# A change to a kernel

A Trainium2 kernel in Tile. Each change is traced through the code before it is run; then its result is given, and at the end why.

## The inputs

From the reference program:

~~~python
D_MODEL = 1024
BATCH = 1
SEQ = 1024
DEPTH = 1
N_META = 16
CHUNK = 128
PAD = CHUNK - N_META
CONF_WIDTH = D_MODEL
CONF_KERNEL = 31
SSM_INNER = 2 * D_MODEL
SSM_HEAD_DIM = 64
SSM_HEADS = SSM_INNER // SSM_HEAD_DIM
SSM_GROUPS = 4
SSM_STATE = 128
SSM_CONV = 7
XBC_WIDTH = SSM_INNER + 2 * SSM_GROUPS * SSM_STATE
N_BRANCHES = 2
N_EXPERTS = 16
CAPACITY_FACTOR = 2
EXPERT_FF = 2 * D_MODEL
OFF_CONF = 0
OFF_Z = OFF_CONF + 2 * CONF_WIDTH
OFF_XBC = OFF_Z + SSM_INNER
OFF_DT = OFF_XBC + XBC_WIDTH
OFF_GATE = OFF_DT + 2 * SSM_HEADS
IN_WIDTH = OFF_GATE + N_BRANCHES * D_MODEL
EPS = 1e-6
kernel_name = "hybrid_conformer_ssd_ecmoe_encoder"
_drawn_inputs = setup_inputs
def setup_inputs(seed: int = 0) -> dict:
    key = jax.random.key(seed)
    ks = jax.random.split(key, 24)
    f32 = jnp.float32
    nrm = lambda k, shape, scale: jax.random.normal(k, shape, f32) * scale
    gain = lambda k, shape: 1.0 + 0.02 * jax.random.normal(k, shape, f32)
    L = DEPTH
    dt0 = jnp.exp(jax.random.uniform(ks[10], (L, 2, SSM_HEADS), f32, np.log(1e-3), np.log(1e-1)))
    dt_bias = dt0 + jnp.log(-jnp.expm1(-dt0))
    a_log = jnp.log(jax.random.uniform(ks[11], (L, 2, SSM_HEADS), f32, 1.0, 16.0))
    return {
        "x": jax.random.normal(ks[0], (BATCH, SEQ, D_MODEL), f32),
        "meta_tokens": nrm(ks[1], (N_META, D_MODEL), 1.0),
        "w_norm_mix": gain(ks[2], (L, D_MODEL)),
        "w_in": nrm(ks[3], (L, D_MODEL, IN_WIDTH), D_MODEL ** -0.5),
        "w_conf_dw": nrm(ks[4], (L, CONF_KERNEL, CONF_WIDTH), CONF_KERNEL ** -0.5),
        "b_conf_dw": nrm(ks[5], (L, CONF_WIDTH), 0.02),
        "conf_ln_g": gain(ks[6], (L, CONF_WIDTH)),
        "conf_ln_b": nrm(ks[7], (L, CONF_WIDTH), 0.02),
        "w_conf_out": nrm(ks[8], (L, CONF_WIDTH, D_MODEL), CONF_WIDTH ** -0.5),
        "w_ssm_conv": nrm(ks[9], (L, SSM_CONV, XBC_WIDTH), SSM_CONV ** -0.5),
        "b_ssm_conv": nrm(ks[12], (L, XBC_WIDTH), 0.02),
        "ssm_dt_bias": dt_bias,
        "ssm_a_log": a_log,
        "ssm_d": gain(ks[13], (L, SSM_HEADS)),
        "w_ssm_norm": gain(ks[14], (L, SSM_INNER)),
        "w_ssm_out": nrm(ks[15], (L, SSM_INNER, D_MODEL), SSM_INNER ** -0.5),
        "w_out": nrm(ks[16], (L, D_MODEL, D_MODEL), D_MODEL ** -0.5),
        "w_norm_ffn": gain(ks[17], (L, D_MODEL)),
        "w_router": nrm(ks[18], (L, D_MODEL, N_EXPERTS), D_MODEL ** -0.5),
        "w_exp_gate": nrm(ks[19], (L, N_EXPERTS, D_MODEL, EXPERT_FF), D_MODEL ** -0.5),
        "w_exp_up": nrm(ks[20], (L, N_EXPERTS, D_MODEL, EXPERT_FF), D_MODEL ** -0.5),
        "w_exp_down": nrm(ks[21], (L, N_EXPERTS, EXPERT_FF, D_MODEL), EXPERT_FF ** -0.5),
        "w_norm_final": gain(ks[22], (D_MODEL,)),
    }
def setup_inputs(seed=0):
    import zlib
    import numpy as np
    out = dict(_drawn_inputs(seed))
    spreads = {}
    factors = {'w_norm_mix': 2.868,
     'b_conf_dw': 4.038,
     'conf_ln_g': 5.467,
     'conf_ln_b': 7.576,
     'b_ssm_conv': 3.067,
     'ssm_d': 124.592,
     'w_ssm_norm': 4.429,
     'w_norm_ffn': 4.205,
     'w_norm_final': 22.52}
    for name, (base, spread) in spreads.items():
        noise = np.random.default_rng([zlib.crc32(name.encode()), seed]).standard_normal(out[name].shape)
        drawn = base * np.exp(spread * noise) if base else spread * noise
        out[name] = __import__('jax').numpy.asarray(drawn.astype(out[name].dtype))
    for name, factor in factors.items():
        out[name] = (out[name] * factor).astype(out[name].dtype)
    return out
~~~

## The kernel

This version passes the check below.

~~~python
from contextlib import ExitStack
import concourse.bass as bass
import concourse.tile as tile
from concourse import mybir
from concourse._compat import with_exitstack
F32 = mybir.dt.float32
FR = mybir.dt.float32r
BF = mybir.dt.bfloat16
F16 = mybir.dt.float16
I32 = mybir.dt.int32
AF = mybir.ActivationFunctionType
OP = mybir.AluOpType
AX = mybir.AxisListType
PSUM = bass.MemoryType.PSUM
DRAM = bass.MemoryType.DRAM
P = 128
D = 1024
NMETA = 16
T = 1040
KD = 8
H = 32
GR = 4
HG = 8
NE = 16
CAP = 130
FF = 2048
EPS = 1e-6
TK = 31
TS = 7
TOK = [(0, 16)] + [(16 + 128 * i, 128) for i in range(8)]
NTT = len(TOK)
NCH = [(0, 348), (348, 346), (694, 346)]
OFF_Z, OFF_XBC, OFF_DT, OFF_GATE = 2048, 4096, 7168, 7232
@with_exitstack
def tile_block(ctx, tc, x, meta_tokens, w_norm_mix, w_in, w_conf_dw, b_conf_dw, conf_ln_g, conf_ln_b,
               w_conf_out, w_ssm_conv, b_ssm_conv, ssm_dt_bias, ssm_a_log, ssm_d, w_ssm_norm, w_ssm_out,
               w_out, w_norm_ffn, w_router, w_exp_gate, w_exp_up, w_exp_down, w_norm_final, out, dbg=None):
    nc = tc.nc
    pe, act, dve, pool = nc.tensor, nc.scalar, nc.vector, nc.gpsimd
    def dump(name, ap, dst=None):
        if dbg is not None and name in dbg:
            d = dbg[name]
            nc.sync.dma_start(d if dst is None else dst(d), ap)
    dram = ctx.enter_context(tc.tile_pool(name="dram", bufs=1, space=DRAM))
    xbc_d = dram.tile([24, P, T], F32, name="xbc_d")
    conf_d = dram.tile([KD, P, T], F32, name="conf_d")
    gate_d = dram.tile([16, P, T], F32, name="gate_d")
    yz_d = dram.tile([16, P, T], F32, name="yz_d")
    xk_d = dram.tile([NTT, P, 20 * P], F32, name="xk_d")
    cs_d = dram.tile([64, T], F32, name="cs_d")
    hn_d = dram.tile([T, 2, D], F16, name="hn_d")
    h2_d = dram.tile([T, D], F32, name="h2_d")
    consts = ctx.enter_context(tc.tile_pool(name="consts", bufs=1))
    ident = consts.tile([P, P], F32, name="ident")
    ones = consts.tile([P, P], F32, name="ones")
    tri = {k: consts.tile([P, P], F32, name=f"tri_{k}") for k in ("le", "ge", "gt", "lt")}
    pool.memset(ones, 1.0)
    def tri_mask(dst, base, sign):
        pool.affine_select(out=dst, in_=ones, compare_op=OP.is_ge, fill=0.0, base=base,
                           pattern=[[sign, P]], channel_multiplier=-sign)
    tri_mask(tri["le"], 0, 1)
    tri_mask(tri["ge"], 0, -1)
    tri_mask(tri["lt"], -1, 1)
    tri_mask(tri["gt"], -1, -1)
    dve.tensor_mul(ident, tri["le"], tri["ge"])
    eps = consts.tile([P, 1], F32, name="eps")
    dve.memset(eps, EPS)
    cp = consts.tile([P, KD, 36], F32, name="cp")
    sp = consts.tile([P, 24, 8], F32, name="sp")
    d2 = consts.tile([P, 16], F32, name="d2")
    dtb = consts.tile([64, 1], F32, name="dtb")
    aneg = consts.tile([64, 1], F32, name="aneg")
    dtw = consts.tile([P, NTT, 2, 64], F32, name="dtw")
    ncs = consts.tile([P, NTT, 64], F32, name="ncs")
    etot = consts.tile([P, NTT, 64], F32, name="etot")
    ssq = consts.tile([P, T], F32, name="ssq")
    nc.sync.dma_start(dtb, ssm_dt_bias[0].rearrange("d (h o) -> (d h) o", o=1))
    nc.sync.dma_start(aneg, ssm_a_log[0].rearrange("d (h o) -> (d h) o", o=1))
    act.activation(out=aneg, in_=aneg, func=AF.Exp)
    dve.tensor_scalar_mul(aneg, aneg, -1.0)
    pool.memset(ssq, 0.0)
    def mm3(ps, wh, wl, xh, xl, K):
        for k in range(K):
            pe.matmul(ps, wh(k), xh(k), start=(k == 0), stop=False)
            pe.matmul(ps, wh(k), xl(k), start=False, stop=False)
            pe.matmul(ps, wl(k), xh(k), start=False, stop=(k == K - 1))
    def rsqrt_mean(dst, src, n):
        act.activation(out=dst, in_=src, func=AF.Sqrt, scale=1.0 / n, bias=eps[:dst.shape[0]])
        dve.reciprocal(dst, dst)
    wstack = ctx.enter_context(ExitStack())
    wraw = wstack.enter_context(tc.tile_pool(name="wraw", bufs=3))
    wsp = wstack.enter_context(tc.tile_pool(name="wsp", bufs=2))
    mps = wstack.enter_context(tc.tile_pool(name="mps", bufs=3, space=PSUM))
    def load_w(w, col0, K, ncol=P):
        t = wraw.tile([P, KD, P], F32, name="wr")
        nc.sync.dma_start(t[:, :K, :ncol], w[:, col0:col0 + ncol].rearrange("(k p) c -> p k c", p=P))
        return t
    def split_w(raw, K=KD):
        wh = wsp.tile([P, KD, P], FR, name="wh")
        wl = wsp.tile([P, KD, P], FR, name="wl")
        r = raw[:, :K]
        act.activation(out=wh[:, :K], in_=r, func=AF.Copy)
        dve.tensor_sub(wl[:, :K], r, wh[:, :K].bitcast(F32))
        return wh, wl
    with tc.tile_pool(name="upool", bufs=1) as upool, tc.tile_pool(name="stage", bufs=2) as stage:
        def wtile(col0):
            return split_w(load_w(w_in[0], col0, KD))
        uh = upool.tile([P, KD, T], FR, name="uh")
        ul = upool.tile([P, KD, T], FR, name="ul")
        with tc.tile_pool(name="a_sb", bufs=2) as sb, tc.tile_pool(name="a_ps", bufs=4, space=PSUM) as aps:
            wmix = sb.tile([P, D], F32, name="wmix", bufs=1)
            nc.scalar.dma_start(wmix, w_norm_mix[0].partition_broadcast(P))
            xts = []
            for c, (t0, L) in enumerate(TOK):
                xt = sb.tile([P, D], F32, name="xt", bufs=4)
                eng = nc.scalar if c % 2 else nc.sync
                eng.dma_start(xt[:L], meta_tokens if c == 0 else x[0, t0 - 16:t0 - 16 + L])
                scr = sb.tile([P, D], F32, name="scr")
                ss = sb.tile([P, 1], F32, name="ss")
                act.activation(out=scr[:L], in_=xt[:L], func=AF.Square, accum_out=ss[:L])
                rsqrt_mean(ss[:L], ss[:L], D)
                dve.scalar_tensor_tensor(xt[:L], xt[:L], ss[:L], wmix[:L], op0=OP.mult, op1=OP.mult)
                for q in range(2):
                    ps = aps.tile([P, 4, P], F32, name="tp")
                    for j in range(4):
                        k = 4 * q + j
                        pe.transpose(ps[:, j, :L], xt[:L, k * P:(k + 1) * P], ident[:L, :L])
                    uu = uh[:, 4 * q:4 * q + 4, t0:t0 + L]
                    act.activation(out=uu, in_=ps[:, :, :L], func=AF.Copy)
                    dve.tensor_sub(ul[:, 4 * q:4 * q + 4, t0:t0 + L], ps[:, :, :L], uu.bitcast(F32))
            prow = sb.tile([36, D], F32, name="prow", bufs=1)
            nc.gpsimd.dma_start(prow[:TK], w_conf_dw[0])
            nc.gpsimd.dma_start(prow[31:32], b_conf_dw)
            nc.gpsimd.dma_start(prow[32:33], conf_ln_g)
            nc.gpsimd.dma_start(prow[33:34], conf_ln_b)
            nc.gpsimd.dma_start(prow[34:36], w_ssm_norm[0].rearrange("(r c) -> r c", r=2))
            srow = sb.tile([8, 3 * D], F32, name="srow", bufs=1)
            nc.gpsimd.dma_start(srow[:TS], w_ssm_conv[0])
            nc.gpsimd.dma_start(srow[7:8], b_ssm_conv)
            db = sb.tile([P, H], F32, name="db", bufs=1)
            nc.gpsimd.dma_start(db, ssm_d[0].partition_broadcast(P))
            for hh in range(2):
                dve.tensor_copy(d2[64 * hh:64 * hh + 64], db[64 * hh:64 * hh + 64, hh::2])
            ps = aps.tile([P, KD, 36], F32, name="tp")
            for j in range(KD):
                pe.transpose(ps[:, j], prow[:, j * P:(j + 1) * P], ident[:36, :36])
            dve.tensor_copy(cp, ps)
            ps = aps.tile([P, 24, 8], F32, name="tp")
            for j in range(24):
                pe.transpose(ps[:, j], srow[:, j * P:(j + 1) * P], ident[:8, :8])
            dve.tensor_copy(sp, ps)
        def proj(wsplit, t0, n):
            ps = mps.tile([P, 512], F32, name="mm")
            wh, wl = wsplit
            mm3(ps[:, :n], lambda k: wh[:, k, :], lambda k: wl[:, k, :],
                lambda k: uh[:, k, t0:t0 + n], lambda k: ul[:, k, t0:t0 + n], KD)
            return ps[:, :n]
        with tc.tile_pool(name="b1", bufs=2) as b1, tc.tile_pool(name="b1ps", bufs=2, space=PSUM) as b1ps:
            def do_dt():
                w = split_w(load_w(w_in[0], OFF_DT, KD))
                tt = [b1.tile([64, T], F32, name=f"dt{i}", bufs=1) for i in range(4)]
                v, e, s, s2 = tt
                for t0, n in NCH:
                    ps = proj(w, t0, n)
                    act.activation(out=v[:, t0:t0 + n], in_=ps[:64], func=AF.Identity, bias=dtb)
                act.activation(out=e, in_=v, func=AF.Abs)
                act.activation(out=e, in_=e, func=AF.Exp, scale=-1.0)
                dve.tensor_scalar_add(s, e, 2.0)
                dve.reciprocal(s, s)
                dve.tensor_mul(s, s, e)
                dve.tensor_mul(s2, s, s)
                dve.tensor_scalar(e, s2, 1.0 / 17, 1.0 / 15, op0=OP.mult, op1=OP.add)
                dve.tensor_mul(e, e, s2)
                for m in (13, 11, 9, 7, 5, 3):
                    dve.scalar_tensor_tensor(e, e, 1.0 / m, s2, op0=OP.add, op1=OP.mult)
                dve.scalar_tensor_tensor(e, e, 1.0, s, op0=OP.add, op1=OP.mult)
                dve.tensor_scalar_max(v, v, 0.0)
                dve.scalar_tensor_tensor(v, e, 2.0, v, op0=OP.mult, op1=OP.add)
                dump("dt", v)
                dve.tensor_scalar_mul(s, v, aneg)
                cst = b1.tile([P, NTT, 64], F32, name="cst", bufs=1)
                at = b1.tile([P, NTT, 64], F32, name="at", bufs=1)
                pool.memset(at[:, 0], 0.0)
                pool.memset(dtw[:, 0], 0.0)
                for c, (t0, L) in enumerate(TOK):
                    ps = b1ps.tile([P, 2, 64], F32, name="dtp")
                    pe.transpose(ps[:L, 0], v[:, t0:t0 + L], ident[:64, :64])
                    pe.transpose(ps[:L, 1], s[:, t0:t0 + L], ident[:64, :64])
                    act.activation(out=dtw[:L, c, 0], in_=ps[:L, 0], func=AF.Copy)
                    act.activation(out=at[:L, c], in_=ps[:L, 1], func=AF.Copy)
                def cums(lf, lb, fin):
                    for d, l in ((0, lf), (1, lb)):
                        ps = b1ps.tile([P, NTT, 32], F32, name="dtp")
                        pe.matmul(ps, l, at[:, :, 32 * d:32 * d + 32], start=True, stop=True)
                        fin(ps, slice(32 * d, 32 * d + 32))
                def fin_cs(ps, h):
                    act.activation(out=cst[:, :, h], in_=ps, func=AF.Copy)
                    dve.tensor_scalar_mul(ncs[:, :, h], ps, -1.0)
                def fin_dec(ps, h):
                    w_ = dtw[:, :, 1, h]
                    act.activation(out=w_, in_=ps, func=AF.Exp)
                    dve.tensor_mul(w_, w_, dtw[:, :, 0, h])
                def fin_tot(ps, h):
                    act.activation(out=etot[:, :, h], in_=ps, func=AF.Exp)
                cums(tri["le"], tri["ge"], fin_cs)
                cums(tri["gt"], tri["lt"], fin_dec)
                cums(ones, ones, fin_tot)
                for c, (t0, L) in enumerate(TOK):
                    ps = b1ps.tile([64, P], F32, name="dtp")
                    pe.transpose(ps[:, :L], cst[:L, c], ident[:L, :L])
                    act.activation(out=e[:, t0:t0 + L], in_=ps[:, :L], func=AF.Copy)
                nc.gpsimd.dma_start(cs_d, e)
            def do_xbc(j, w):
                pre = b1.tile([P, T + 6], F32, name="pre")
                pool.memset(pre[:, 0:3], 0.0)
                pool.memset(pre[:, T + 3:T + 6], 0.0)
                for t0, n in NCH:
                    ps = proj(w, t0, n)
                    act.activation(out=pre[:, 3 + t0:3 + t0 + n], in_=ps, func=AF.Copy)
                po = b1.tile([P, T], F32, name="po")
                act.activation(out=po, in_=pre[:, 0:T], func=AF.Identity, scale=sp[:, j, 0:1], bias=sp[:, j, 7:8])
                for m in range(1, TS):
                    dve.scalar_tensor_tensor(po, pre[:, m:m + T], sp[:, j, m:m + 1], po, op0=OP.mult, op1=OP.add)
                act.activation(out=po, in_=po, func=AF.Silu)
                nc.gpsimd.dma_start(xbc_d[j], po)
                if j < 20:
                    xt = b1.tile([P, NTT, P], F32, name="xt")
                    for c0 in (0, 1, 5):
                        cs = range(c0, min(c0 + 4, NTT)) if c0 else range(1)
                        ps = b1ps.tile([P, 4, P], F32, name="xtp")
                        for c in cs:
                            t0, L = TOK[c]
                            pe.transpose(ps[:L, c - c0], po[:, t0:t0 + L], ident)
                        L = TOK[c0][1]
                        act.activation(out=xt[:L, c0:c0 + len(cs)], in_=ps[:L, :len(cs)], func=AF.Copy)
                    cols = slice(j * P, j * P + P)
                    nc.gpsimd.dma_start(xk_d[0, :NMETA, cols], xt[:NMETA, 0])
                    nc.gpsimd.dma_start(xk_d[1:, :, cols].rearrange("c p n -> p c n"), xt[:, 1:])
            def do_conf(j, wa, wg):
                ci = b1.tile([P, T + 30], F32, name="ci")
                pool.memset(ci[:, 0:15], 0.0)
                pool.memset(ci[:, T + 15:T + 30], 0.0)
                for t0, n in NCH:
                    pg = proj(wg, t0, n)
                    sg = b1.tile([P, 348], F32, name="sg")
                    act.activation(out=sg[:, :n], in_=pg, func=AF.Sigmoid)
                    pa = proj(wa, t0, n)
                    dve.tensor_mul(ci[:, 15 + t0:15 + t0 + n], pa, sg[:, :n])
                co = b1.tile([P, T], F32, name="co")
                act.activation(out=co, in_=ci[:, 0:T], func=AF.Identity, scale=cp[:, j, 0:1], bias=cp[:, j, 31:32])
                for m in range(1, TK):
                    dve.scalar_tensor_tensor(co, ci[:, m:m + T], cp[:, j, m:m + 1], co, op0=OP.mult, op1=OP.add)
                nc.gpsimd.dma_start(conf_d[j], co)
            do_dt()
            for i in range(8):
                do_conf(i, wtile(i * P), wtile(D + i * P))
                for j in range(3 * i, 3 * i + 3):
                    do_xbc(j, wtile(OFF_XBC + j * P))
        dump("xbc", xbc_d)
        dump("conf", conf_d)
        with tc.tile_pool(name="s1", bufs=1) as s1, tc.tile_pool(name="s2", bufs=2) as s2, \
                tc.tile_pool(name="sps", bufs=1, space=PSUM) as sps:
            def gate_tile(j):
                w = wtile(OFF_GATE + j * P)
                st = stage.tile([P, T], F32, name="st")
                for t0, n in NCH:
                    ps = proj(w, t0, n)
                    act.activation(out=st[:, t0:t0 + n], in_=ps, func=AF.Sigmoid)
                nc.gpsimd.dma_start(gate_d[j], st)
            def z_tile(j, y):
                w = wtile(OFF_Z + j * P)
                st = stage.tile([P, T], F32, name="st")
                for t0, n in NCH:
                    ps = proj(w, t0, n)
                    act.activation(out=st[:, t0:t0 + n], in_=ps, func=AF.Silu)
                dve.tensor_mul(st, st, y)
                nc.gpsimd.dma_start(yz_d[j], st)
                sq = stage.tile([P, T], F32, name="sq", bufs=1)
                act.activation(out=sq, in_=st, func=AF.Square)
                pool.tensor_add(ssq, ssq, sq)
            fill = [(gate_tile, j, None) for j in range(16)]
            def filler():
                if fill:
                    f, j, y = fill.pop(0)
                    f(j) if y is None else f(j, y)
            def group(g):
                h0 = HG * g
                xs = [s1.tile([P, T], F32, name=f"xs{i}") for i in range(4)]
                Bt = s1.tile([P, T], F32, name="Bt")
                Ct = s1.tile([P, T], F32, name="Ct")
                for i in range(4):
                    nc.scalar.dma_start(xs[i], xbc_d[4 * g + i])
                nc.scalar.dma_start(Bt, xbc_d[16 + g])
                nc.scalar.dma_start(Ct, xbc_d[20 + g])
                Sb = s1.tile([P, 8, 512], F32, name="Sb")
                def bc(t, L):
                    return t[:L].unsqueeze(2).to_broadcast([L, HG, 64])
                def tok_major(c):
                    L = TOK[c][1]
                    xk = s2.tile([P, 512], F32, name="xk", bufs=3)
                    Bk = s2.tile([P, P], F32, name="Bk", bufs=3)
                    nc.scalar.dma_start(xk[:L], xk_d[c, :L, 512 * g:512 * g + 512])
                    nc.scalar.dma_start(Bk[:L], xk_d[c, :L, 2048 + P * g:2048 + P * g + P])
                    return xk, Bk
                def scaled(xk, c, d, w):
                    L = TOK[c][1]
                    o = s2.tile([P, 512], F32, name="xw", bufs=4)
                    pool.tensor_mul(o[:L].rearrange("p (h q) -> p h q", q=64),
                                    xk[:L].rearrange("p (h q) -> p h q", q=64),
                                    bc(dtw[:, c, w, 32 * d + h0:32 * d + h0 + HG], L))
                    return o
                def state(xB, c, d, prev, dst):
                    L = TOK[c][1]
                    xw = scaled(xB[0], c, d, 1)
                    ps = sps.tile([P, 512], F32, name="st_ps")
                    pe.matmul(ps, xB[1][:L], xw[:L], start=True, stop=True)
                    if prev is None:
                        act.activation(out=dst, in_=ps, func=AF.Copy)
                    else:
                        tmp = s2.tile([P, 512], F32, name="stmp", bufs=1)
                        pool.tensor_mul(tmp.rearrange("p (h q) -> p h q", q=64),
                                        prev.rearrange("p (h q) -> p h q", q=64),
                                        bc(etot[:, c, 32 * d + h0:32 * d + h0 + HG], P))
                        dve.tensor_add(dst, ps, tmp)
                for c in range(8, 0, -1):
                    xB = tok_major(c)
                    state(xB, c, 1, Sb[:, c] if c < 8 else None, Sb[:, c - 1])
                    if c % 2 == 0:
                        filler()
                Sf = None
                for c, (t0, L) in enumerate(TOK):
                    xB = tok_major(c)
                    rows, Es = [], []
                    for d in range(2):
                        row = s2.tile([P, HG, P], F32, name="row", bufs=3)
                        E = s2.tile([P, HG, P], F32, name="E")
                        nc.sync.dma_start(row[:, :, :L],
                                          cs_d[32 * d + h0:32 * d + h0 + HG, t0:t0 + L].partition_broadcast(P))
                        for j in range(HG):
                            hh = 32 * d + h0 + j
                            dve.tensor_scalar(E[:L, j, :L], row[:L, j, :L], ncs[:L, c, hh:hh + 1], 0.0,
                                              op0=OP.add, op1=OP.min)
                        act.activation(out=E[:L, :, :L], in_=E[:L, :, :L], func=AF.Exp)
                        if c != 8 * d:
                            act.activation(out=row[:, :, :L], in_=row[:, :, :L], func=AF.Exp)
                            dve.tensor_mul(row[:, :, :L], row[:, :, :L],
                                           Ct[:, t0:t0 + L].unsqueeze(1).to_broadcast([P, HG, L]))
                        rows.append(row)
                        Es.append(E)
                    ps = sps.tile([P, P], F32, name="cb")
                    pe.matmul(ps[:L, :L], Bt[:, t0:t0 + L], Ct[:, t0:t0 + L], start=True, stop=True)
                    cbm = s2.tile([P, 2, P], F32, name="cbm")
                    dve.tensor_mul(cbm[:L, 0, :L], ps[:L, :L], tri["le"][:L, :L])
                    dve.tensor_mul(cbm[:L, 1, :L], ps[:L, :L], tri["ge"][:L, :L])
                    for d in range(2):
                        Ed = Es[d][:L, :, :L]
                        dve.tensor_mul(Ed, Ed, cbm[:L, d, :L].unsqueeze(1).to_broadcast([L, HG, L]))
                    xd = [scaled(xB[0], c, 0, 0), scaled(xB[0], c, 1, 0)]
                    py = sps.tile([P, 4, P], F32, name="py", bufs=2)
                    for i in range(4):
                        terms = []
                        for d in range(2):
                            terms.append((xd[d], Es[d], L))
                        if c > 0:
                            terms.append((Sf, rows[0], P))
                        if c < 8:
                            terms.append((Sb[:, c], rows[1], P))
                        for q, (lt, rt, K) in enumerate(terms):
                            for hh in range(2):
                                j = 2 * i + hh
                                pe.matmul(py[64 * hh:64 * hh + 64, i, :L], lt[:K, 64 * j:64 * j + 64],
                                          rt[:K, j, :L], start=(q == 0), stop=(q == len(terms) - 1),
                                          skip_group_check=True)
                    for i in range(4):
                        xx = xs[i][:, t0:t0 + L]
                        dve.scalar_tensor_tensor(xx, xx, d2[:, 4 * g + i:4 * g + i + 1], py[:, i, :L],
                                                 op0=OP.mult, op1=OP.add)
                    if c < 8:
                        Sn = s2.tile([P, 512], F32, name="Sf")
                        state(xB, c, 0, Sf, Sn)
                        Sf = Sn
                    filler()
                return xs
            for g in range(GR):
                ys = group(g)
                for i in range(4):
                    dump(f"y{4 * g + i}", ys[i])
                while fill and g < GR - 1 and len(fill) > 8 * (GR - 1 - g):
                    filler()
                for i in range(4):
                    z_tile(4 * g + i, ys[i])
            while fill:
                filler()
        dump("gate", gate_d)
        dump("yz", yz_d)
    right = ctx.enter_context(ExitStack())
    accp = right.enter_context(tc.tile_pool(name="accp", bufs=1, side="right"))
    acc = accp.tile([P, KD, T], F32, name="acc")
    with tc.tile_pool(name="cpool", bufs=1) as cpool, tc.tile_pool(name="lnps", bufs=1, space=PSUM) as lnps:
        rs = cpool.tile([P, T], F32, name="rs")
        mean = cpool.tile([P, T], F32, name="mean")
        cc = cpool.tile([P, KD, T], F32, name="cc")
        def ones_sum(pss, src, first, last):
            for (t0, n), ps in zip(NCH, pss):
                pe.matmul(ps[:, :n], ones, src[:, t0:t0 + n], start=first, stop=last)
        def sums():
            return [lnps.tile([P, 512], F32, name=f"ln{i}") for i in range(3)]
        def conf_norm():
            for j in range(KD):
                nc.scalar.dma_start(cc[:, j], conf_d[j])
            pss = sums()
            for j in range(KD):
                ones_sum(pss, cc[:, j], j == 0, j == KD - 1)
            for (t0, n), ps in zip(NCH, pss):
                act.activation(out=mean[:, t0:t0 + n], in_=ps[:, :n], func=AF.Copy, scale=1.0 / D)
            pss = sums()
            for j in range(KD):
                dve.tensor_sub(cc[:, j], cc[:, j], mean)
                sq = cpool.tile([P, T], F32, name="lsq")
                act.activation(out=sq, in_=cc[:, j], func=AF.Square)
                ones_sum(pss, sq, j == 0, j == KD - 1)
            for (t0, n), ps in zip(NCH, pss):
                rsqrt_mean(mean[:, t0:t0 + n], ps[:, :n], D)
            for j in range(KD):
                dve.tensor_mul(cc[:, j], cc[:, j], mean)
                act.activation(out=cc[:, j], in_=cc[:, j], func=AF.Silu, scale=cp[:, j, 32:33], bias=cp[:, j, 33:34])
        with tc.tile_pool(name="yp", bufs=2) as yp:
            for g in range(GR):
                yh = yp.tile([P, 4, T], FR, name="yh")
                yl = yp.tile([P, 4, T], FR, name="yl", bufs=1)
                for i in range(4):
                    j = 4 * g + i
                    st = yp.tile([P, T], F32, name="yst")
                    nc.scalar.dma_start(st, yz_d[j])
                    w = cp[:, j % 8, 34 + j // 8:35 + j // 8]
                    act.activation(out=yh[:, i], in_=st, func=AF.Copy, scale=w)
                    dve.scalar_tensor_tensor(yl[:, i], st, w, yh[:, i].bitcast(F32), op0=OP.mult, op1=OP.subtract)
                for e in range(KD):
                    wh, wl = split_w(load_w(w_ssm_out[0, 512 * g:512 * g + 512], e * P, 4), 4)
                    for t0, n in NCH:
                        ps = mps.tile([P, 512], F32, name="mm")
                        mm3(ps[:, :n], lambda k: wh[:, k, :], lambda k: wl[:, k, :],
                            lambda k: yh[:, k, t0:t0 + n], lambda k: yl[:, k, t0:t0 + n], 4)
                        a_ = acc[:, e, t0:t0 + n]
                        if g == 0:
                            act.activation(out=a_, in_=ps[:, :n], func=AF.Copy)
                        else:
                            dve.tensor_add(a_, ps[:, :n], a_)
                if g == 0:
                    pss = sums()
                    ones_sum(pss, ssq, True, True)
                    for (t0, n), ps in zip(NCH, pss):
                        rsqrt_mean(rs[:, t0:t0 + n], ps[:, :n], 2 * D)
                    conf_norm()
        with tc.tile_pool(name="chl", bufs=1) as chl, tc.tile_pool(name="gst", bufs=2) as gst:
            ch = chl.tile([P, KD, T], FR, name="ch")
            cl = chl.tile([P, KD, T], FR, name="cl")
            for j in range(KD):
                act.activation(out=ch[:, j], in_=cc[:, j], func=AF.Copy)
                dve.tensor_sub(cl[:, j], cc[:, j], ch[:, j].bitcast(F32))
            for e in range(KD):
                gt = gst.tile([P, 2, T], F32, name="gt")
                nc.scalar.dma_start(gt[:, 0], gate_d[e])
                nc.scalar.dma_start(gt[:, 1], gate_d[8 + e])
                dve.tensor_mul(gt[:, 1], gt[:, 1], rs)
                dve.tensor_mul(acc[:, e], acc[:, e], gt[:, 1])
                wh, wl = split_w(load_w(w_conf_out[0], e * P, KD))
                for t0, n in NCH:
                    ps = mps.tile([P, 512], F32, name="mm")
                    mm3(ps[:, :n], lambda k: wh[:, k, :], lambda k: wl[:, k, :],
                        lambda k: ch[:, k, t0:t0 + n], lambda k: cl[:, k, t0:t0 + n], KD)
                    dve.tensor_mul(gt[:, 0, t0:t0 + n], ps[:, :n], gt[:, 0, t0:t0 + n])
                dve.tensor_add(acc[:, e], acc[:, e], gt[:, 0])
                dump("m", acc[:, e], dst=lambda d: d[e])
    wstack.close()
    rt = ctx.enter_context(tc.tile_pool(name="rt", bufs=1))
    aff = rt.tile([P, NTT, NE], F32, name="aff")
    aux = rt.tile([P, NTT, NE, 5], BF, name="aux")
    sx = rt.tile([P, 2], F32, name="sx")
    with tc.tile_pool(name="mhl", bufs=1) as mhl, tc.tile_pool(name="wo", bufs=1) as wop, \
            tc.tile_pool(name="eps_", bufs=2, space=PSUM) as eps_:
        mh = mhl.tile([P, KD, T], FR, name="mh")
        ml = mhl.tile([P, KD, T], FR, name="ml")
        woh = wop.tile([P, KD, D], FR, name="woh")
        wol = wop.tile([P, KD, D], FR, name="wol")
        for k in range(KD):
            wr = wop.tile([P, D], F32, name="wor", bufs=3)
            nc.sync.dma_start(wr, w_out[0, k * P:k * P + P])
            act.activation(out=woh[:, k], in_=wr, func=AF.Copy)
            dve.tensor_sub(wol[:, k], wr, woh[:, k].bitcast(F32))
            act.activation(out=mh[:, k], in_=acc[:, k], func=AF.Copy)
            dve.tensor_sub(ml[:, k], acc[:, k], mh[:, k].bitcast(F32))
        right.close()
        with tc.tile_pool(name="et", bufs=2, side="right") as et:
            wffn = et.tile([P, D], F32, name="wffn", bufs=1)
            nc.scalar.dma_start(wffn, w_norm_ffn[0].partition_broadcast(P))
            wabs = et.tile([P, D], F32, name="wabs", bufs=1)
            act.activation(out=wabs, in_=wffn, func=AF.Abs)
            dve.tensor_reduce(out=sx[:, 0:1], in_=wabs, axis=AX.X, op=OP.max)
            dve.tensor_scalar(sx[:, 0:1], sx[:, 0:1], 32.0, 2.0 ** -110, op0=OP.mult, op1=OP.max)
            sxi = sx.bitcast(I32)
            dve.tensor_scalar(sxi[:, 0:1], sxi[:, 0:1], 23, 23, op0=OP.logical_shift_right, op1=OP.logical_shift_left)
            dve.tensor_scalar(sxi[:, 1:2], sxi[:, 0:1], -1.0, float(268 << 23), op0=OP.mult, op1=OP.add)
            dve.tensor_scalar(sxi[:, 0:1], sxi[:, 0:1], float(14 << 23), None, op0=OP.subtract)
            wr_ = et.tile([P, KD, NE], F32, name="wrt", bufs=1)
            nc.scalar.dma_start(wr_, w_router[0].rearrange("(k p) e -> p k e", p=P))
            for c, (t0, L) in enumerate(TOK):
                xt = et.tile([P, D], F32, name="xt")
                nc.scalar.dma_start(xt[:L], meta_tokens if c == 0 else x[0, t0 - 16:t0 - 16 + L])
                for q in range(2):
                    ps = eps_.tile([P, 512], F32, name="wps")
                    cols = slice(512 * q, 512 * q + 512)
                    mm3(ps, lambda k: mh[:, k, t0:t0 + P], lambda k: ml[:, k, t0:t0 + P],
                        lambda k: woh[:, k, cols], lambda k: wol[:, k, cols], KD)
                    dve.tensor_add(xt[:L, cols], ps[:L], xt[:L, cols])
                nc.gpsimd.dma_start(h2_d[t0:t0 + L], xt[:L])
                hn = et.tile([P, D], F32, name="hn")
                ss = et.tile([P, 1], F32, name="ss")
                act.activation(out=hn[:L], in_=xt[:L], func=AF.Square, accum_out=ss[:L])
                rsqrt_mean(ss[:L], ss[:L], D)
                dve.scalar_tensor_tensor(hn[:L], xt[:L], ss[:L], wffn[:L], op0=OP.mult, op1=OP.mult)
                hhl = et.tile([P, 2, D], F16, name="hhl")
                act.activation(out=hhl[:L, 0], in_=hn[:L], func=AF.Copy, scale=sx[:L, 1:2])
                dve.scalar_tensor_tensor(hhl[:L, 1], hn[:L], sx[:L, 1:2], hhl[:L, 0], op0=OP.mult, op1=OP.subtract)
                nc.gpsimd.dma_start(hn_d[t0:t0 + L], hhl[:L])
                dump("hn", hn[:L], dst=lambda d: d[t0:t0 + L])
                hnT = et.tile([P, KD, P], F32, name="hnT")
                for q in range(2):
                    ps = eps_.tile([P, 4, P], F32, name="tps")
                    for i in range(4):
                        k = 4 * q + i
                        pe.transpose(ps[:, i, :L], hn[:L, k * P:k * P + P], ident[:L, :L])
                    act.activation(out=hnT[:, 4 * q:4 * q + 4, :L], in_=ps[:, :, :L], func=AF.Copy)
                ps = eps_.tile([NE, P], F32, name="lps", bufs=1)
                for k in range(KD):
                    pe.matmul(ps[:, :L], wr_[:, k], hnT[:, k, :L], start=(k == 0), stop=(k == KD - 1))
                lg = et.tile([NE, P], F32, name="lg")
                act.activation(out=lg[:, :L], in_=ps[:, :L], func=AF.Copy)
                ps = eps_.tile([P, NE], F32, name="lgt", bufs=1)
                pe.transpose(ps[:L], lg[:, :L], ident[:NE, :NE])
                mx = et.tile([P, 2], F32, name="mx")
                dve.tensor_reduce(out=mx[:L, 0:1], in_=ps[:L], axis=AX.X, op=OP.max, negate=True)
                ex = et.tile([P, NE], F32, name="ex")
                act.activation(out=ex[:L], in_=ps[:L], func=AF.Exp, bias=mx[:L, 0:1], accum_out=mx[:L, 1:2])
                dve.reciprocal(mx[:L, 1:2], mx[:L, 1:2])
                dve.tensor_scalar_mul(aff[:L, c], ex[:L], mx[:L, 1:2])
                a_ = aux[:L, c]
                dve.tensor_copy(a_[:, :, 2], aff[:L, c])
                dve.tensor_sub(ex[:L], aff[:L, c], a_[:, :, 2])
                dve.tensor_copy(a_[:, :, 3], ex[:L])
                dve.tensor_sub(a_[:, :, 4], ex[:L], a_[:, :, 3])
                dump("aff", aff[:L, c], dst=lambda d: d[t0:t0 + L])
    dump("h1", h2_d)
    HC = CAP // 2
    with tc.tile_pool(name="ring", bufs=5) as ring, tc.tile_pool(name="split", bufs=3) as split, tc.tile_pool(name="mo", bufs=2) as mo, \
            tc.tile_pool(name="mps2", bufs=2, space=PSUM) as mps2:
        identh = rt.tile([P, P], F16, name="identh")
        dve.tensor_copy(identh, ident)
        onesb = rt.tile([P, P], BF, name="onesb")
        dve.tensor_copy(onesb, ones)
        iot = rt.tile([P, CAP], F32, name="iot")
        pool.iota(iot, pattern=[[1, CAP]], base=0, channel_multiplier=0, allow_small_or_imprecise_dtypes=True)
        prt = rt.tile([P, 1], F32, name="prt")
        pool.iota(prt, pattern=[[0, 1]], base=0, channel_multiplier=1, allow_small_or_imprecise_dtypes=True)
        for c, (t0, L) in enumerate(TOK):
            pool.memset(aux[:, c, :, 0], float(t0))
        dve.tensor_copy(aux[:, :, :, 1], prt.unsqueeze(1).to_broadcast([P, NTT, NE]))
        class Route:
            def __init__(self, e):
                self.e = e
                self.row = mo.tile([P, T], F32, name="row", bufs=1)
                self.cnt = mo.tile([P, NTT, 3], F32, name="cnt")
                self.oh = mo.tile([P, NTT, CAP], BF, name="oh", bufs=1)
            def spread(self):
                for cs in ((0, 1, 2, 3), (4, 5, 6, 7), (8,)):
                    ps = mps2.tile([P, 512], F32, name="rp")
                    b0 = TOK[cs[0]][0]
                    for c in cs:
                        t0, L = TOK[c]
                        pe.transpose(ps[:, t0 - b0:t0 - b0 + L],
                                     aff[:L, c, self.e:self.e + 1].to_broadcast([L, P]), ident[:L, :L])
                    n = t0 + L - b0
                    act.activation(out=self.row[:, b0:b0 + n], in_=ps[:, :n], func=AF.Copy)
            def rank(self, c):
                row, cnt = self.row, self.cnt
                t0, L = TOK[c]
                junk = mo.tile([P, T], BF, name="junk", bufs=1)
                a_ = aff[:L, c, self.e:self.e + 1]
                if c:
                    dve.tensor_scalar(junk[:L, :t0], row[:L, :t0], a_, None, op0=OP.is_ge, op1=OP.add,
                                      accum_out=cnt[:L, c, 0:1])
                dve.tensor_scalar(junk[:L, t0:], row[:L, t0:], a_, cnt[:L, c, 0:1] if c else None,
                                  op0=OP.is_gt, op1=OP.add, accum_out=cnt[:L, c, 1:2])
                dve.scalar_tensor_tensor(junk[:L, :L], row[:L, t0:t0 + L], a_, tri["gt"][:L, :L],
                                         op0=OP.is_equal, op1=OP.mult, accum_out=cnt[:L, c, 2:3])
                dve.tensor_scalar(self.oh[:L, c], iot[:L], cnt[:L, c, 1:2], cnt[:L, c, 2:3],
                                  op0=OP.subtract, op1=OP.is_equal)
            def gather(self):
                ps = mps2.tile([HC, 2, 5], F32, name="rp")
                for h in range(2):
                    for c, (t0, L) in enumerate(TOK):
                        pe.matmul(ps[:, h], self.oh[:L, c, HC * h:HC * h + HC], aux[:L, c, self.e],
                                  start=(c == 0), stop=(c == 8))
                sl = mo.tile([HC, 2, 5], F32, name="sl")
                act.activation(out=sl, in_=ps, func=AF.Copy)
                self.idx = [mo.tile([HC, 1], I32, name=f"idx{h}") for h in range(2)]
                self.wgt = mo.tile([HC, 2], F32, name="wgt")
                for h in range(2):
                    dve.tensor_add(self.idx[h], sl[:, h, 0:1], sl[:, h, 1:2])
                dve.tensor_add(self.wgt, sl[:, :, 2], sl[:, :, 3])
                dve.tensor_add(self.wgt, self.wgt, sl[:, :, 4])
                self.xgs = []
                for h in range(2):
                    xg = mo.tile([HC, 2, D], F16, name="xg")
                    nc.gpsimd.indirect_dma_start(out=xg.rearrange("p a d -> p (a d)"), out_offset=None,
                                                 in_=hn_d.rearrange("t a d -> t (a d)"),
                                                 in_offset=bass.IndirectOffsetOnAxis(ap=self.idx[h][:, :1], axis=0))
                    self.xgs.append(xg)
            def turn(self):
                self.xT = [mo.tile([P, KD, CAP], F16, name=f"xT{i}") for i in range(2)]
                for i in range(2):
                    for k0 in (0, 4):
                        ps = mps2.tile([P, 4, 2, HC + 1], F16, name="rp")
                        for k in range(k0, k0 + 4):
                            for h in range(2):
                                pe.transpose(ps[:, k - k0, h, :HC], self.xgs[h][:, i, k * P:k * P + P],
                                             identh[:HC, :HC])
                        act.activation(out=self.xT[i][:, k0:k0 + 4].rearrange("p k (h c) -> p k h c", h=2),
                                       in_=ps[:, :, :, :HC], func=AF.Copy)
            def pieces(self):
                return [[self.spread, lambda: self.rank(0), lambda: self.rank(1)],
                        [lambda: self.rank(2), lambda: self.rank(3)],
                        [lambda: self.rank(4), lambda: self.rank(5)],
                        [lambda: self.rank(6), lambda: self.rank(7)],
                        [lambda: self.rank(8), self.gather], [], [self.turn], []]
        def scales(q):
            sq = mo.tile([P, 2], BF, name="sqb")
            dve.tensor_copy(sq, q)
            ps = mps2.tile([P, 2], F32, name="sps", bufs=1)
            pe.matmul(ps, onesb, sq, start=True, stop=True)
            sc = mo.tile([P, 3, 2], F32, name="sc", bufs=4)
            sci = sc.bitcast(I32)
            dve.tensor_scalar_max(sc[:, 0], ps, 1e-36)
            dve.tensor_scalar(sci[:, 0], sci[:, 0], 24, 23, op0=OP.logical_shift_right, op1=OP.logical_shift_left)
            dve.tensor_scalar(sci[:, 1], sci[:, 0], -1.0, float(204 << 23), op0=OP.mult, op1=OP.add)
            dve.tensor_scalar(sci[:, 2], sci[:, 0], float(50 << 23), None, op0=OP.add)
            dve.tensor_scalar_mul(sc[:, 2], sc[:, 2], sx[:, 0:1])
            return sc
        def gate_up(e, q, xT, ac):
            t = ring.tile([P, 2, KD, 256], F32, name="wst")
            wh = split.tile([P, 2, KD, 256], F16, name="wh")
            wl = split.tile([P, 2, KD, 256], F16, name="wl")
            sq = mo.tile([P, 2], F32, name="sq")
            for i, w in enumerate((w_exp_gate, w_exp_up)):
                nc.sync.dma_start(t[:, i], w[0, e, :, 256 * q:256 * q + 256].rearrange("(k p) f -> p k f", p=P))
                act.activation(out=wl[:, i].bitcast(BF), in_=t[:, i], func=AF.Square, accum_out=sq[:, i:i + 1])
            sc = scales(sq)
            for i in range(2):
                pool.tensor_scalar(wh[:, i], t[:, i], sc[:, 1, i:i + 1], 1.0, op0=OP.mult, op1=OP.mult)
                dve.scalar_tensor_tensor(wl[:, i], t[:, i], sc[:, 1, i:i + 1], wh[:, i], op0=OP.mult,
                                         op1=OP.subtract)
            pss = []
            for i in range(2):
                ps = mps2.tile([P, 2, CAP], F32, name="gu", bufs=3)
                for f in range(2):
                    cols = slice(f * P, f * P + P)
                    mm3(ps[:, f], lambda k: wh[:, i, k, cols], lambda k: wl[:, i, k, cols],
                        lambda k: xT[0][:, k], lambda k: xT[1][:, k], KD)
                pss.append(ps)
            sil = mo.tile([P, 2, CAP], F32, name="sil")
            act.activation(out=sil, in_=pss[0], func=AF.Silu, scale=sc[:, 2, 0:1])
            dve.scalar_tensor_tensor(ac[:, 2 * q:2 * q + 2], pss[1], sc[:, 2, 1:2], sil, op0=OP.mult, op1=OP.mult)
        dn = {}
        def down(e, q, ac, r):
            if q == 0:
                dn["yo"] = mo.tile([HC, 2, D], F32, name="yo", bufs=1)
            yo = dn["yo"]
            if q % 2 == 0:
                dn["t"] = ring.tile([P, 16, 256], F32, name="wst")
                nc.sync.dma_start(dn["t"], w_exp_down[0, e, :, P * q:P * q + 256].rearrange("(k p) f -> p k f", p=P))
            t, c0 = dn["t"], q % 2 * P
            yT = mo.tile([P, CAP], F32, name="yT")
            ps = mps2.tile([P, CAP], F32, name="dn")
            for k in range(16):
                pe.matmul(ps, t[:, k, c0:c0 + P], ac[:, k], start=(k == 0), stop=(k == 15))
            act.activation(out=yT, in_=ps, func=AF.Copy)
            ps = mps2.tile([HC, 2, P], F32, name="dn")
            for h in range(2):
                pe.transpose(ps[:, h], yT[:, HC * h:HC * h + HC], ident)
            for h in range(2):
                dve.tensor_scalar_mul(yo[:, h, P * q:P * q + P], ps[:, h], r.wgt[:, h:h + 1])
            if q == 7:
                for h in range(2):
                    nc.gpsimd.indirect_dma_start(out=h2_d, in_=yo[:, h], in_offset=None, compute_op=OP.add,
                                                 out_offset=bass.IndirectOffsetOnAxis(ap=r.idx[h][:, :1], axis=0),
                                                 oob_is_err=True)
        cur, prev = Route(0), None
        for fs in cur.pieces():
            for f in fs:
                f()
        for e in range(NE + 1):
            nxt = Route(e + 1) if e + 1 < NE else None
            ac = mo.tile([P, 16, CAP], F32, name="ac") if e < NE else None
            pieces = nxt.pieces() if nxt else [[]] * 8
            for q in range(8):
                if e < NE:
                    gate_up(e, q, cur.xT, ac)
                if prev:
                    down(e - 1, q, *prev)
                for f in pieces[q]:
                    f()
            prev, cur = (ac, cur), nxt
    with tc.tile_pool(name="fin", bufs=3) as fin:
        wfin = fin.tile([P, D], F32, name="wfin", bufs=1)
        nc.scalar.dma_start(wfin, w_norm_final.partition_broadcast(P))
        for c in range(1, NTT):
            t0, L = TOK[c]
            ht = fin.tile([P, D], F32, name="ht")
            (nc.sync if c % 2 else nc.scalar).dma_start(ht, h2_d[t0:t0 + L])
            scr = fin.tile([P, D], F32, name="fscr")
            ss = fin.tile([P, 1], F32, name="fss")
            act.activation(out=scr, in_=ht, func=AF.Square, accum_out=ss)
            rsqrt_mean(ss, ss, D)
            dve.scalar_tensor_tensor(scr, ht, ss, wfin, op0=OP.mult, op1=OP.mult)
            (nc.sync if c % 2 else nc.scalar).dma_start(out[0, t0 - 16:t0 - 16 + L], scr)
_INS = ['x', 'meta_tokens', 'w_norm_mix', 'w_in', 'w_conf_dw', 'b_conf_dw', 'conf_ln_g', 'conf_ln_b', 'w_conf_out',
        'w_ssm_conv', 'b_ssm_conv', 'ssm_dt_bias', 'ssm_a_log', 'ssm_d', 'w_ssm_norm', 'w_ssm_out', 'w_out',
        'w_norm_ffn', 'w_router', 'w_exp_gate', 'w_exp_up', 'w_exp_down', 'w_norm_final']
_OUTS = [((1, 1024, 1024), 'float32')]
def kernel(**inputs):
    import numpy as _np
    import concourse.bacc as _bacc
    import concourse.tile as _tile
    from concourse import mybir as _mybir
    from concourse.bass_utils import run_bass_kernel_spmd as _run
    nc = _bacc.Bacc("TRN2", target_bir_lowering=False, num_devices=1)
    arrays, args = {}, []
    for name in _INS:
        a = _np.ascontiguousarray(inputs[name])
        arrays[f"in_{name}_dram"] = a
        args.append(nc.dram_tensor(f"in_{name}_dram", a.shape, _mybir.dt.from_np(a.dtype), kind="ExternalInput").ap())
    for i, (shape, dtype) in enumerate(_OUTS):
        dt = _mybir.dt.from_np(_np.dtype(dtype))
        args.append(nc.dram_tensor(f"out_{i}_dram", shape, dt, kind="ExternalOutput").ap())
    with _tile.TileContext(nc, schedule_with_timeline_sim=True) as tc:
        tile_block(tc, *args)
    r = _run(nc, [arrays], core_ids=[0])
    got = tuple(r.results[0][f"out_{i}_dram"] for i in range(len(_OUTS)))
    return got[0]
~~~

## The check

Each version is built for the chip and then run in the instruction-level simulator with its race detector on. The run must end, and the outputs must be finite and agree with the reference within bounds. A version can fail by a data race, a semaphore race, a deadlock, NaN or inf, wrong values, a read of memory that it has not written, or a refusal by the build. The simulator fills memory that was never written with NaN and refuses most reads of bytes that still belong to an earlier tile. Tile gives a tile its slot at its first write; tiles of one tag take their slots in the order in which the code first writes them, while other ready work may be reordered; a deadlock over slots is found when the kernel is built.

## Change 1, to the kernel above

~~~diff
--- before.py
+++ after.py
@@ -603,8 +603,8 @@
                                   start=(c == 0), stop=(c == 8))
                 sl = mo.tile([HC, 2, 5], F32, name="sl")
                 act.activation(out=sl, in_=ps, func=AF.Copy)
-                self.idx = [mo.tile([HC, 1], I32, name=f"idx{h}") for h in range(2)]
-                self.wgt = mo.tile([HC, 2], F32, name="wgt")
+                self.idx = [mo.tile([HC, 1], I32, name=f"idx{h}", bufs=4) for h in range(2)]
+                self.wgt = mo.tile([HC, 2], F32, name="wgt", bufs=4)
                 for h in range(2):
                     dve.tensor_add(self.idx[h], sl[:, h, 0:1], sl[:, h, 1:2])
                 dve.tensor_add(self.wgt, sl[:, :, 2], sl[:, :, 3])
@@ -628,11 +628,8 @@
                         act.activation(out=self.xT[i][:, k0:k0 + 4].rearrange("p k (h c) -> p k h c", h=2),
                                        in_=ps[:, :, :, :HC], func=AF.Copy)
             def pieces(self):
-                return [[self.spread, lambda: self.rank(0), lambda: self.rank(1)],
-                        [lambda: self.rank(2), lambda: self.rank(3)],
-                        [lambda: self.rank(4), lambda: self.rank(5)],
-                        [lambda: self.rank(6), lambda: self.rank(7)],
-                        [lambda: self.rank(8), self.gather], [], [self.turn], []]
+                two = lambda c: [lambda: self.rank(c), lambda: self.rank(c + 1)]
+                return [[self.spread] + two(0), two(2), two(4), two(6), [lambda: self.rank(8), self.gather]]
         def scales(q):
             sq = mo.tile([P, 2], BF, name="sqb")
             dve.tensor_copy(sq, q)
@@ -694,22 +691,35 @@
                     nc.gpsimd.indirect_dma_start(out=h2_d, in_=yo[:, h], in_offset=None, compute_op=OP.add,
                                                  out_offset=bass.IndirectOffsetOnAxis(ap=r.idx[h][:, :1], axis=0),
                                                  oob_is_err=True)
-        cur, prev = Route(0), None
-        for fs in cur.pieces():
+        todo = {}
+        def plan(r, e, q):
+            for i, fs in enumerate(r.pieces()):
+                todo.setdefault((e, q + i), []).extend(fs)
+        routes = {0: Route(0)}
+        for fs in routes[0].pieces():
             for f in fs:
                 f()
+        routes[0].turn()
+        prev = None
         for e in range(NE + 1):
-            nxt = Route(e + 1) if e + 1 < NE else None
+            if e == 0:
+                routes[1] = Route(1)
+                plan(routes[1], 0, 0)
+                todo.setdefault((0, 7), []).append(routes[1].turn)
+            elif e + 1 < NE:
+                todo.setdefault((e, 3), []).append(routes[e + 1].turn)
+            if e + 2 < NE:
+                routes[e + 2] = Route(e + 2)
+                plan(routes[e + 2], e, 0 if e else 3)
             ac = mo.tile([P, 16, CAP], F32, name="ac") if e < NE else None
-            pieces = nxt.pieces() if nxt else [[]] * 8
             for q in range(8):
                 if e < NE:
-                    gate_up(e, q, cur.xT, ac)
+                    gate_up(e, q, routes[e].xT, ac)
                 if prev:
                     down(e - 1, q, *prev)
-                for f in pieces[q]:
+                for f in todo.get((e, q), ()):
                     f()
-            prev, cur = (ac, cur), nxt
+            prev = (ac, routes[e]) if e < NE else None
     with tc.tile_pool(name="fin", bufs=3) as fin:
         wfin = fin.tile([P, D], F32, name="wfin", bufs=1)
         nc.scalar.dma_start(wfin, w_norm_final.partition_broadcast(P))
~~~

### Trace

1. The diff, hunk by hunk.
 - `gather`: tags `idx0`, `idx1` and `wgt` go from the pool default of 2 slots to 4.
 - `pieces`: five lists now instead of eight, and `self.turn` is no longer in them. `two(c)` builds the pair `rank(c)`, `rank(c+1)`.
 - Driver: a dict `todo` keyed by `(e, q)`, a helper `plan`, and a dict `routes`. Route 0 is run whole before the loop. Routes 1 and 2 are both planned in trip e=0, and route e+2 in trip e afterwards. `turn` is placed at `(0, 7)` for route 1 and at `(e, 3)` for route e+1. Tags touched in time: `row` (1 slot), `oh` (1), `junk` (1), `cnt` (2), `rp` (2 PSUM slots), `sl`, `xg`, `xT0`, `xT1` (2 each).
 - End of trip: `prev = (ac, routes[e])` for e < 16, else None.

2. Space. The three tags gain two slots each. The tiles are 4, 4 and 8 bytes per partition, padded to 32 bytes, so the growth is 3·2·32 = 192 bytes. That is small. PSUM tags in `mps2` are unchanged: `rp` 2, `sps` 1, `gu` 3, `dn` 2, which makes 8 banks.

3. Closures. `two = lambda c: [lambda: self.rank(c), lambda: self.rank(c + 1)]` binds c per call, so `two(6)` yields ranks 6 and 7. Ranks 0 to 8 all appear once, and `self.gather` follows `rank(8)` in the fifth list.

4. Slots of `idx` and `wgt`. Route r is gathered, then read last in `down(r, 7, ...)`, which is traced in trip r+1. In trip r+1, route r+3 is gathered at q=4. Live at that moment: r, r+1, r+2, r+3, four tiles. Route r+4 is gathered in trip r+2, after `down(r, 7)`. Do four slots hold? Yes, `bufs=4` covers it, and route r+4's first write comes after the last read in code order.

5. Slots of `xT0` and `xT1`, two each. Route 0's pair is read through `gate_up(0, 7, ...)`. Route 1's `turn` at (0, 7) takes the second slot. Route 2's `turn` at (1, 3) takes route 0's slot, whose last read is already traced. Route e+1 is turned at (e, 3), before trip e+1 reads `routes[e].xT`. For e=14 `routes[15].turn` runs at (14, 3), and e=15 adds none. No read precedes its write.

6. Slots of `xg`, two, both used by one gather. Route 1 gathers at (0, 4) and turns at (0, 7). Route 2's gather is also at (0, 7). Which comes first in that list? `todo.setdefault((0, 7), []).append(routes[1].turn)` runs before `plan(routes[2], 0, 3)`, so the list is `[r1.turn, r2.rank(8), r2.gather]`. The turn's reads are traced before the new `xg` writes. In trip 1, route 2 turns at q=3 and route 3 gathers at q=4. That order holds in later trips too.

7. The single-slot tags in trip 0. `plan(routes[1], 0, 0)` fills:
 - q=0: r1.spread, rank 0, 1
 - q=1: rank 2, 3
 - q=2: rank 4, 5
 - q=3: rank 6, 7
 - q=4: rank 8, gather

 `plan(routes[e + 2], e, 0 if e else 3)` with e=0 starts at 3, so these are appended:
 - q=3: r2.spread, r2.rank 0, 1
 - q=4: r2.rank 2, 3
 - q=5: rank 4, 5
 - q=6: rank 6, 7
 - q=7: rank 8, gather

 The traced order at q=3 is r1.rank(6), r1.rank(7), r2.spread, r2.rank(0), r2.rank(1). At q=4 it is r1.rank(8), r1.gather, r2.rank(2), r2.rank(3). The two routes overlap.

8. Question: can r2's `row` get a slot at (0, 3)? The tag is `name="row", bufs=1`. The first write of r2's row is `act.activation(out=self.row[:, b0:b0 + n], ...)` in `spread`. The slot holds r1's row, which is released only when all its accessors are done. One accessor, r1.rank(8), is traced later, at (0, 4), and reads `row[:L, :t0]` and `row[:L, t0:]`. So r2.spread waits on r1.rank(8).

9. Question: can reordering save it by running r1.rank(8) first? Its operands are r1's row, `aff`, the constants `tri["gt"]` and `iot`, and r1's `cnt` and `oh`, none of which come from r2. However, it writes a fresh `junk = mo.tile([P, T], BF, name="junk", bufs=1)`. Tiles of one tag are first written in code order. r2.rank(0) and r2.rank(1) create their `junk` at (0, 3), ahead of r1.rank(8)'s at (0, 4). So the first write of r1.rank(8)'s junk must follow that of r2.rank(0)'s.

10. r2.rank(0) writes its junk with `dve.tensor_scalar(junk[:L, t0:], row[:L, t0:], ...)`, which reads r2's row. That row is written by r2.spread. The cycle is closed:
 - r2.spread's write of `row` waits for release of r1's row, hence r1.rank(8)
 - r1.rank(8) waits for the `junk` turn, hence r2.rank(0)
 - r2.rank(0) waits for r2's row, hence r2.spread

 No choice of schedule breaks it, since each edge is a data dependence, a release, or the tag order.

11. A second cycle through `oh`, also one slot. r2.rank(0) ends with a write to `self.oh[:L, c]`, which needs r1's `oh` released. That needs the matmuls of r1.gather at (0, 4), and these read the slice written by r1.rank(8). r1.rank(8) again needs its `junk` behind the junks of r2.rank(0) and r2.rank(1). The slot of r2.rank(1)'s junk is free only after r2.rank(0)'s junk is done, but r2.rank(1) also writes r2's `oh`, whose slot r1 still holds. r2.rank(1)'s own junk is then not released, because its `scalar_tensor_tensor` needs r2's `row`. The `row` block alone is enough.

12. The PSUM tag `rp` has two slots. r2.spread uses three `rp` tiles, and each is drained by an activation into r2's row, which cannot start. Two slots fill with undrained transposes. r1.gather's `ps` of tag `rp` comes after them, so r1.gather is stuck as well, and with it r1.turn and trip 1.

13. Later trips. For e ≥ 1, `plan(routes[e + 2], e, 0)` starts at q=0 and the route is gathered at q=4. Route 2 gathers at (0, 7) and route 3 spreads at (1, 0). Trips from 1 on have no such overlap, so the fault sits only in trip 0, where two routes share q=3 and q=4.

14. Weighing. The indices, the four-deep `idx` and `wgt`, the `xg` and `xT` timing and the space all close. The overlap of r1 and r2 at (0, 3) and (0, 4) with `bufs=1` on `row`, `oh` and `junk` gives a slot cycle that holds on every schedule. It is met when slots are given out at the build, before anything is simulated. The forecast is a deadlock over slots found by the build.

Verdict before the run: it deadlocks (chance of passing: 3 in 100).

### Result

The version deadlocked.

~~~text
DeadlockException: Deadlock detected!
Tile rp_15430 (needed by I-15431, InstMatmult from kernel.py::580) is waiting for a slot of tag 'rp' (without tag= or offset=, a tile's tag is its name) of pool 'mps2' (bufs=2); all of that tag's slots are held by rp_15418, rp_15424.
Tile row_14868 (needed by I-15423, InstActivation from kernel.py::583) is waiting for a slot of tag 'row' (without tag= or offset=, a tile's tag is its name) of pool 'mo' (bufs=1); all of that tag's slots are held by row_14865.
Tile wl_16584 (needed by I-16587, InstActivation from kernel.py::653) is waiting for a slot of tag 'wl' (without tag= or offset=, a tile's tag is its name) of pool 'split' (bufs=3); all of that tag's slots are held by wl_16094, wl_16268, wl_16425.
Tile wst_17424 (needed by I-17428, InstDMACopy from kernel.py::652) is waiting for a slot of tag 'wst' (without tag= or offset=, a tile's tag is its name) of pool 'ring' (bufs=5); all of that tag's slots are held by wst_16582, wst_16781, wst_16971, wst_17118, wst_17267.
If the tiles on a line above must be live at the same time, raise bufs= for their tag or give some of them another tag.
  line 755, in kernel: with _tile.TileContext(nc, schedule_with_timeline_sim=True) as tc:
~~~

## Trying a fix

Steps 7 to 10 and 12 found it: `row_14868` waits for `row_14865` (bufs=1), and `rp_15430` for `rp_15418` and `rp_15424` (bufs=2). Route 1 can be gathered before route 2 starts at q=3; packing two of its lists per q does that and keeps the lookahead.

~~~diff
--- before.py
+++ after.py
@@ -693,7 +693,7 @@
                                                  oob_is_err=True)
         todo = {}
-        def plan(r, e, q):
+        def plan(r, e, q, n=1):
             for i, fs in enumerate(r.pieces()):
-                todo.setdefault((e, q + i), []).extend(fs)
+                todo.setdefault((e, q + i // n), []).extend(fs)
         routes = {0: Route(0)}
         for fs in routes[0].pieces():
@@ -705,5 +705,5 @@
             if e == 0:
                 routes[1] = Route(1)
-                plan(routes[1], 0, 0)
+                plan(routes[1], 0, 0, 2)
                 todo.setdefault((0, 7), []).append(routes[1].turn)
             elif e + 1 < NE:
~~~

With `i // 2`, the five lists of route 1 fall at q = 0, 0, 1, 1, 2, so its last `rank` and its gather precede `routes[2].spread` at q=3. At q=7 `routes[1].turn` still precedes the gather that reuses `xg`. Later trips are unchanged and no tile grows. The remaining risk is a space total or a semantic fault in trips that the build never reached; the traced slot orders there close. Chance of passing: 90 in 100.

The patched version passed the check.

The pass confirms that route 1's gather at q=2, before route 2's `spread` at q=3, removes the deadlock: route 2's `row` still waits for route 1's, but nothing that releases route 1's now waits on route 2. It does not show the `junk` edge separately, and the patched version was not run on a chip. The patch cures the fault for the check. It gives up the overlap of the two routes and the one-list-per-q spacing of route 1. A second `row` slot is another place to mend, untested, at 4160 more bytes per partition.

## Why change 1 failed

By the check's rules, a slot is given at a tile's first write, and tiles of one tag are first written in code order. A one-slot tag therefore needs the earlier user's last read to be free of any wait on the later user's writes, through shared scratch tags such as `junk` too. Before the change, each trip planned only one route, from `spread` to `gather`, so two routes never met in these slots.

On a chip. The build stops while the instructions are being ordered, so no program exists and nothing reaches a chip.

The trace in hindsight. The forecast was right. Steps 7 to 10 decided it: the shared pieces at q=3 and q=4, then `row` against `junk`. The message confirms step 8's wait on `row` and step 12's "Two slots fill with undrained transposes"; it does not show the `junk` edge of step 9.

Step 11 is false in "A second cycle through `oh`". The write of `self.oh[:L, c]` is the last instruction of `rank`, after every access to `junk`. With `row` free, the junks of route 2's `rank(0)` and `rank(1)` could be finished and released, and route 1's `rank(8)` could go on. So `oh` adds a wait but no cycle of its own. The patched version no longer has this overlap.

To carry over. When a change plans two users of a tag over the same steps and the tag has too few slots for both, list the traced order. An access of the earlier user that is traced after the later user's first write is harmless as long as it does not wait on that write in any way, be it through data, through the release of another tag's slots such as `rp`, or through the first-write order of a shared tag such as `junk`.
